# A change to a kernel

A Trainium2 kernel in Tile. Each change is traced through the code before it is run; then its result is given, and at the end why.

## The inputs

From the reference program:

~~~python
D_MODEL = 1024
BATCH = 1
SEQ = 1024
DEPTH = 2
N_MIXERS = 4
ROPE_THETA = 500000.0
Q_BLOCK = 128
LN_EPS = 1e-5
RMS_EPS = 1e-6
MAX_POS_OFFSET = 4096
DIFF_HEADS = 8
DIFF_HEAD_DIM = 64
FOX_HEADS = 16
FOX_HEAD_DIM = 64
MLA_HEADS = 16
MLA_NOPE = 64
MLA_ROPE = 32
MLA_V = 64
MLA_Q_RANK = 384
MLA_KV_RANK = 256
MOBA_HEADS = 16
MOBA_HEAD_DIM = 64
MOBA_BLOCK = 256
MOBA_TOPK = 3
MOBA_Q_CHUNK = 32
PARTIAL_ROT = 64 // 4
D_FF = 2816
CONV_WIDTH = 3
DEEPNORM_ALPHA = (2 * DEPTH) ** 0.25
DEEPNORM_BETA = (8 * DEPTH) ** -0.25
kernel_name = 'hybrid_interleaved_diff_fox_mla_moba_convffn'
~~~

The reference program's inputs, by name, type and shape:

~~~text
x: float32 [1, 1024, 1024]
positions: int32 [1, 1024]
diff_w_qkv: float32 [1, 1024, 3072]
diff_lambda_q1: float32 [1, 64]
diff_lambda_k1: float32 [1, 64]
diff_lambda_q2: float32 [1, 64]
diff_lambda_k2: float32 [1, 64]
diff_subln_g: float32 [1, 128]
diff_w_o: float32 [1, 1024, 1024]
fox_w_in: float32 [1, 1024, 3088]
fox_b_f: float32 [1, 16]
fox_w_o: float32 [1, 1024, 1024]
mla_w_down: float32 [0, 1024, 672]
mla_q_norm_g: float32 [0, 384]
mla_kv_norm_g: float32 [0, 256]
mla_w_uq: float32 [0, 384, 1536]
mla_w_ukv: float32 [0, 256, 2048]
mla_w_o: float32 [0, 1024, 1024]
moba_w_qkv: float32 [0, 1024, 3072]
moba_w_o: float32 [0, 1024, 1024]
ffn_w_in: float32 [2, 1024, 5632]
ffn_conv_w: float32 [2, 3, 2816]
ffn_conv_b: float32 [2, 2816]
ffn_w_out: float32 [2, 2816, 1024]
ln1_g: float32 [2, 1024]
ln1_b: float32 [2, 1024]
ln2_g: float32 [2, 1024]
ln2_b: float32 [2, 1024]
~~~

## The kernel

This version passes the check below. Parts that the changes do not touch are left out, as marked.

~~~python
import math
from contextlib import ExitStack
from functools import partial
import numpy as np
import concourse.bass as bass
from concourse import mybir
F32 = mybir.dt.float32
F32R = mybir.dt.float32r
BF16 = mybir.dt.bfloat16
I32 = mybir.dt.int32
AF = mybir.ActivationFunctionType
ALU = mybir.AluOpType
AX = mybir.AxisListType
PSUM = bass.MemoryType.PSUM
DRAM = bass.MemoryType.DRAM
P = 128
S = 1024
D = 1024
KT = D // P
NP = 8
FF = 2816
NF = FF // P
DH = 64
ALPHA = math.sqrt(2.0)
LN_EPS = 1e-5
RMS_EPS = 1e-6
LAM_INIT = 0.2
BIG = 3.0e38
ROPE_THETA = 500000.0
AHEAD = 6
EARLY = 8
D_EV, D_ROT, D_CUT, D_TV = 1, 9, 14, 1
LAG, VLAG, W_C = 1, 0, 2
FL = 1
TR = ((0, 1), (2, 3, 4), (5, 6, 7), ())
PIN = 1
D_MV = 2
WARM, EARLY0 = 11, 4
D_RD = 4
PSF, PSN, PN17 = (0,), 3, 0
PN1, PN2, PN3 = 256, 0, 256
PF = (0, 0, 0, 0)
S2, S3 = 1, 0
M7, G4 = 15, 8
ORDER = (0, 2, 1, 3)
T_ST, N_R, N_A = 2, 4, 6
X0_A, X0_B, X1 = 1, 2.5, 12
W_V, FRAC = 1, 0
POOL_SUMS = (1, 2, 5, 6, 7)
class Trunk:
    def __init__(self, ctx, tc, ins, out):
        self.tc, self.nc = tc, tc.nc
        self.i, self.out = ins, out
        pool = lambda **k: ctx.enter_context(tc.tile_pool(**k))
        self.cp = pool(name="const", bufs=1)
        self.xp = pool(name="act", bufs=16)
        self.wp = pool(name="wgt", bufs=3)
        self.qp = pool(name="qkv", bufs=7)
        self.tp = pool(name="tmp", bufs=4)
        self.pp = pool(name="prob", bufs=5)
        self.tt = pool(name="probT", bufs=3)
        self.lp = pool(name="bcast", bufs=2)
        self.sp = pool(name="small", bufs=8)
        self.ps = pool(name="psS", bufs=2, space=PSUM)
        self.pm = pool(name="psM", bufs=4, space=PSUM)
        self.dr = pool(name="scr", bufs=1, space=DRAM)
        self.nid = 0
    def nm(self, s):
        self.nid += 1
        return f"{s}_{self.nid}"
    def small(self, w=1, tag="sm", bufs=8):
        return self.sp.tile([P, w], F32, tag=f"{tag}{w}", name=self.nm(tag), bufs=bufs)
    def tmp(self, dt=F32, pool=None, tag="t", **k):
        return (pool or self.tp).tile([P, 1024], dt, tag=tag, name=self.nm(tag), **k)
    def split(self, hi, lo, src, scale=None):
        nc = self.nc
        nc.scalar.activation(hi, src, AF.Copy, scale=1.0 if scale is None else scale)
        if scale is None:
            nc.vector.tensor_tensor(lo, src, hi.bitcast(F32), op=ALU.subtract)
        else:
            nc.vector.scalar_tensor_tensor(
                lo, src, scale, hi.bitcast(F32), op0=ALU.mult, op1=ALU.subtract)
    def mm3(self, out, wh, wl, xh, xl, start, stop, onto=False):
        mm = partial(self.nc.tensor.matmul, skip_group_check=onto)
        mm(out, wh, xh, start=start, stop=False)
        mm(out, wh, xl, start=False, stop=False)
        mm(out, wl, xh, start=False, stop=stop)
    def weight(self, src):
        return self.cut(self.fetch(src))
    def fetch(self, src):
        st = self.wp.tile([P, 1024], F32, tag="wst", name=self.nm("wst"), bufs=2)
        self.nc.sync.dma_start(st, src)
        return st
    def cut(self, st, alt=None):
        if alt:
            wh, wl = alt
        else:
            wh = self.wp.tile([P, 1024], F32R, tag="wh", name=self.nm("wh"))
            wl = self.wp.tile([P, 1024], F32R, tag="wl", name=self.nm("wl"))
        self.split(wh, wl, st)
        return wh, wl
    def consts(self):
        nc, cp, i = self.nc, self.cp, self.i
        self.ident = cp.tile([P, P], F32, name="ident")
        nc.sync.dma_start(self.ident, i["ident"])
        mask = self.spare()[:, :P]
        nc.sync.dma_start(mask, i["mask"])
        self.mask = cp.tile([P, 1024], BF16, name="mask")
        nc.gpsimd.memset(self.mask[:, :1024 - P], 0.0)
        nc.vector.tensor_scalar(self.mask[:, 1024 - P:], mask, -1.0, None, op0=ALU.mult)
        self.qz = [[cp.tile([P, P], F32R, name=f"qz{h}{b}") for b in range(2)] for h in range(2)]
        for h in range(2):
            for t in self.qz[h]:
                nc.gpsimd.memset(t[64 - 64 * h:128 - 64 * h, :].bitcast(F32), 0.0)
        self.nz = [0, 0]
        self.ones = cp.tile([P, P], F32, name="ones")
        nc.vector.memset(self.ones, 1.0)
        self.cw, self.cb = [], []
        for l in range(2):
            cw = cp.tile([P, NF, 3], F32, name=f"cw{l}")
            cb = cp.tile([P, NF], F32, name=f"cb{l}")
            nc.sync.dma_start(cw, i["cw"][l])
            nc.sync.dma_start(cb, i["cb"][l])
            self.cw.append(cw)
            self.cb.append(cb)
        self.eps_rms = cp.tile([P, 1], F32, name="eps_rms")
        nc.vector.memset(self.eps_rms, RMS_EPS)
        self.eps_ln = cp.tile([P, 1], F32, name="eps_ln")
        nc.vector.memset(self.eps_ln, LN_EPS)
        self.gsub = cp.tile([P, 1], F32, name="gsub")
        nc.sync.dma_start(self.gsub, i["subln"])
        nc.vector.tensor_scalar(self.gsub, self.gsub, (1.0 - LAM_INIT) * -0.5 / P, None, op0=ALU.mult)
    def lam(self):
        nc = self.nc
        lv = self.spare()[:, :4 * DH].rearrange("p (a d) -> p a d", a=4)
        nc.sync.dma_start(lv, self.i["lam"].broadcast_to([P, 4, DH]))
        d = self.cp.tile([P, 2], F32, name="lamd")
        for j in range(2):
            nc.vector.tensor_tensor(lv[:, 2 * j], lv[:, 2 * j], lv[:, 2 * j + 1], op=ALU.mult)
            nc.vector.tensor_reduce(d[:, j:j + 1], lv[:, 2 * j], axis=AX.X, op=ALU.add)
        nc.scalar.activation(d, d, AF.Exp)
        self.nlam = self.cp.tile([P, 1], F32, name="nlam")
        nc.vector.tensor_tensor(self.nlam, d[:, 1:2], d[:, 0:1], op=ALU.subtract)
        nc.vector.tensor_scalar(self.nlam, self.nlam, -LAM_INIT, None, op0=ALU.add)
    def spare(self, dt=F32):
        return self.qp.tile([P, 1024], dt, tag="q1", name=self.nm("sp"))
    def rope_angles(self):
        nc, q = self.nc, self.nc.gpsimd
        rot = self.rot = self.cp.tile([P, 2], F32, name="rot")
        nc.scalar.dma_start(rot, self.i["rot"])
        pos = self.spare(I32)[:, :P]
        nc.scalar.dma_start(pos, self.i["pos"])
        a = self.spare()
        self.angles = [a[:, j * P:j * P + P] for j in range(4)]
        self.tab = a[:, 2 * P:4 * P]
        return pos
# ... lines 157 to 175 left out
    def rope_tables(self):
# ... lines 177 to 181 left out
        tab = self.lp.tile([P, 1024], F32, tag="lg", name="rope")
        turns = tab.rearrange("p (k s j) -> p s k j", s=2, j=P)
        self.cos, self.sin = turns[:, 0], turns[:, 1]
        dr = self.dr.tile([64, 1024], F32, name="rope")
# ... lines 186 to 193 left out
    def exp_table(self):
        nc = self.nc
        with self.tc.tile_critical():
            nc.scalar.preload_act_table_set("natural_log_exp_and_others")
            for t in self.angles[2:]:
                nc.scalar.copy(t[:, :1], t[:, :1])
    def xtile(self, which):
        return self.xp.tile([P, 512], F32R, tag=which, name=self.nm(which))
    def load_x(self, c, kts=range(0, KT, 2)):
        for kt in kts:
            st = self.tmp(pool=self.pp, tag="p")
            self.nc.sync.dma_start(
                st.rearrange("p (k n) -> p k n", k=2),
                self.i["xT"][:, kt:kt + 2, c * 512:c * 512 + 512])
            for j in range(2):
                h, l = self.xtile("xh"), self.xtile("xl")
                self.split(h, l, st[:, j * 512:j * 512 + 512])
                self.xh[kt + j, c], self.xl[kt + j, c] = h, l
    def dense_steps(self, ps, wh, wl, c, m=P):
        for kt in range(KT):
            self.mm3(ps, wh[:, kt * m:kt * m + m], wl[:, kt * m:kt * m + m],
                     self.xh[kt, c], self.xl[kt, c], kt == 0, kt == KT - 1)
            yield
    def dense(self, *a):
        for _ in self.dense_steps(*a):
            pass
    def mbank(self):
        return self.pm.tile([P, 512], F32, tag="m", name=self.nm("m"))
    def sbank(self):
        return self.ps.tile([P, 1024], F32, tag="s", name=self.nm("s"))
    def qtile(self, par):
        return self.qp.tile([P, 1024], F32R, tag=f"q{par}", name=self.nm("q"))
    def split_q(self, par, src, lo, scale, sl):
        x, y = par
        self.split(x[:, sl], lo, src, scale)
        return x[:, sl], y[:, sl], lo
    def move_q(self, x, y, lo, l):
        dma = lambda d, s: self.nc.sync.dma_start(d.bitcast(F32), s.bitcast(F32))
        if l == 0:
            dma(y[64:128], x[64:128])
            dma(x[64:128], lo[0:64])
            dma(y[0:64], lo[64:128])
        else:
            dma(y[0:64], x[64:128])
            dma(x[64:128], lo[0:64])
            dma(y[64:128], lo[64:128])
    def split_k(self, par, src, sl):
        a, b, lo = [t[:, sl] for t in par[:3]]
        self.split(a, lo, src)
        return (a, b, lo, par[3][:, sl] if len(par) > 3 else None)
    def move_k(self, a, b, lo, lo1):
        dma = lambda d, s: self.nc.sync.dma_start(d.bitcast(F32), s.bitcast(F32))
        dma(b[0:64], a[64:128])
        dma(b[64:128], a[64:128])
        dma(a[64:128], a[0:64])
        if lo1 is not None:
            dma(lo1[0:64], lo[64:128])
    def after(self, n, fn, *args):
        self.queue.append([n, partial(fn, *args)])
    def later(self, fn, *args):
        if self.fill is None:
            fn(*args)
        else:
            self.after(D_MV, fn, *args)
    def step(self):
        next(self.fill, None)
        self.pulse()
    def pulse(self):
        for e in self.queue:
            e[0] -= 1
        due = [e for e in self.queue if e[0] <= 0]
        self.queue = [e for e in self.queue if e[0] > 0]
        for e in due:
            e[1]()
    def ahead(self, i):
        if i < len(self.slabs):
            self.stage[i] = self.fetch(self.slabs[i])
    def ready(self, i):
        if i < len(self.slabs):
            self.w[i] = self.cut(self.stage.pop(i))
    def first_loads(self, pos):
        nc = self.nc
        st = [self.wp.tile([P, 1024], F32, tag="wst", name=self.nm("wst"), bufs=2) for _ in range(2)]
        for s in range(2):
            self.w[s] = [self.wp.tile([P, 1024], F32R, tag=t, name=self.nm(t)) for t in ("wh", "wl")]
# ... lines 279 to 289 left out
    def warm(self):
        nc = self.nc
        w = self.spare(BF16)[:, :512]
        nc.vector.memset(w, 0.0)
        ps = self.mbank()
        for _ in range(WARM):
            nc.tensor.matmul(ps, w[:, :P], w, start=True, stop=True)
# ... lines 297 to 379 left out
    def result(self, l, s, c, ps, dst, t):
        sl = slice(c * 512, c * 512 + 512)
        if dst is not None:
            self.nc.scalar.activation(dst[:, sl], ps, AF.Copy, scale=-DH ** -0.5 if s == 0 else 1.0)
        elif s == 0:
            lo = self.tp.tile([P, 512], F32R, tag="sq", name=self.nm("ql"), bufs=1)
            self.later(self.move_q, *self.split_q(t[:2], ps, lo, -DH ** -0.5, sl), l)
        else:
            self.later(self.move_k, *self.split_k((*t[2:5], t[7]), ps, sl))
    def halves(self, dst, t, c):
        sl = slice(c * 512, c * 512 + 512)
        q, k = dst[0][:, sl], dst[1][:, sl]
        self.later(self.move_q, *self.split_q(t[:2], q, q.bitcast(F32R), None, sl), 0)
        self.later(self.move_k, *self.split_k(t[2:5], k, sl))
    def gather(self, dst, r, c, other=None):
        if "t" not in r:
            r["t"] = self.tmp()
        t = r["t"][:, c * 512:c * 512 + 512]
        for j, x in enumerate(dst[:2]):
            q = other if other and j else self.nc.sync
            for h in range(2):
                rows = 64 * j + 32 * h
                n = slice(c * 512 + h * 256, c * 512 + h * 256 + 256)
                q.dma_start(t[rows:rows + 32, :256], x[48:80, n])
                for y in range(2):
                    q.dma_start(t[rows + y:rows + 32:2, 256:], x[49 - y:80:2, n])
    def turn(self, dst, r, c):
        nc = self.nc
        t = r["t"][:, c * 512:c * 512 + 512]
        r1, r2 = [x.rearrange("p (k j) -> p k j", j=P) for x in (t[:, :256], t[:, 256:])]
        cs = slice(2 * c, 2 * c + 2)
        nc.vector.tensor_tensor(r2, r2, self.sin[:, cs], op=ALU.mult)
        nc.vector.tensor_tensor(r1, r1, self.cos[:, cs], op=ALU.mult)
        nc.vector.tensor_tensor(r2, r2, r1, op=ALU.add)
        for j, x in enumerate(dst[:2]):
            for h in range(2):
                rows = 64 * j + 32 * h
                nc.sync.dma_start(x[48:80, c * 512 + h * 256:c * 512 + h * 256 + 256], t[rows:rows + 32, 256:])
    def turn_v(self, l, g, vf, va, vb, wait=False):
        tb = self.mbank()
        for j in range(4):
            self.nc.tensor.transpose(tb[:, j * P:j * P + P],
                                     vf[:, (4 * g + j) * P:(4 * g + j + 1) * P], self.ident)
        if wait:
            self.after(D_TV, self.cut_v, l, g, tb, va, vb)
        else:
            self.cut_v(l, g, tb, va, vb)
    def cut_v(self, l, g, tb, va, vb):
        if l == 0:
            self.split(va[:, g * 512:g * 512 + 512], vb[:, g * 512:g * 512 + 512], tb)
        else:
            t3 = tb.rearrange("p (k d) -> p k d", k=4)
            v3 = [t.rearrange("p (k d) -> p k d", k=8)[:, 4 * g:4 * g + 4] for t in (va, vb)]
            for h in range(2):
                self.split(v3[h][:, :, 64 * h:64 * h + 64],
                           v3[h][:, :, 64 - 64 * h:128 - 64 * h], t3[:, :, 64 * h:64 * h + 64])
    def scores(self, q, kd, kl, h, qt, l):
# ... lines 437 to 444 left out
        for c in range((ln + 511) // 512):
            ks = slice(c * 512, min(ln, c * 512 + 512))
            nc.tensor.matmul(sb[:, ks], q[:, qt * P:qt * P + P], kd[:, ks], start=True, stop=False)
            nc.tensor.matmul(sb[:, ks], qz[:m], kl[:m, ks], start=False, stop=True)
        return sb, ln
    def top(self, sb, ln):
        mn = self.small(tag="nm")
        self.nc.vector.tensor_tensor_reduce(sb[:, :ln], sb[:, :ln], self.mask[:, 1024 - ln:], 1.0, BIG,
                                            ALU.add, ALU.min, mn)
        return mn
    def groups(self, p):
        return ((0, 4), (4, 8)) if p < NP - 1 else ((0, 4), (4, 6), (6, 8))
    def diff_jobs(self, p, t):
        jobs = []
        for q0, q1 in self.groups(p):
            pts = []
            for qt in range(q0, q1):
                pr = {}
                jobs += [(qt, partial(self.diff_scores, p, t, qt, j, pr, pts)) for j in range(2)]
            jobs[-1] += (Values(self, 0, p, q0, q1, pts, t),)
        return jobs
    def ptile(self, l, p, h, qt):
        if l == 0:
            src = "tttp" "pppt" if p == NP - 1 else "hlpp" "pppp"
        elif p < NP - 1:
            src = ("hlpp" "pptp", "pthl" "pptp")[h]
        else:
            src = ("ttpp" "pptp", "ttpp" "tptp")[h]
        k = src[qt]
        if k in "hl":
            return self.tmp(pool=self.wp, tag="w" + k)
        return self.tmp() if k == "t" else self.tmp(pool=self.pp, tag="p")
    def diff_scores(self, p, t, qt, j, pr, pts):
# ... lines 478 to 480 left out
        yield
        pt = self.tmp(pool=self.wp, tag="wst", bufs=2) if j else self.ptile(0, p, 0, qt)
        nc.scalar.activation(pt[:, :ln], sb[:, :ln], AF.Exp, bias=mn, scale=-1.0, accum_out=lsum)
        yield
        rs = self.small(tag="rs")
        nc.vector.reciprocal(rs, lsum)
        if j == 0:
            nc.vector.tensor_scalar(pt[:, :ln], pt[:, :ln], rs, None, op0=ALU.mult)
            pr["p"] = pt
        else:
            p0 = pr["p"][:, :ln]
            nc.vector.tensor_tensor(rs, rs, self.nlam, op=ALU.mult)
            nc.vector.scalar_tensor_tensor(p0, pt[:, :ln], rs, p0, op0=ALU.mult, op1=ALU.add)
            pts.append(pr["p"])
        yield
    def of_tile(self, p):
        if p not in self.ofs:
            self.ofs[p] = self.otile()
        return self.ofs[p]
    def diff_values(self, of, ob, q0, q1):
        nc, w = self.nc, (q1 - q0) * P
        osl = of[:, q0 * P:q1 * P]
        nc.scalar.copy(osl, ob[:, :w])
        rd = self.tp.tile([P, 512], F32, tag="sq", name=self.nm("sq"), bufs=1)[:, :w]
        nc.scalar.activation(rd, osl, AF.Square)
        for _ in range(1 + FL):
            yield
        ms = self.mbank()[:, :w]
        nc.tensor.matmul(ms, self.ones, rd, start=True, stop=True)
        nc.scalar.activation(rd, ms, AF.Ln, scale=1.0 / P, bias=self.eps_rms)
        nc.scalar.activation(rd, rd, AF.Exp, scale=-0.5)
        nc.vector.scalar_tensor_tensor(ms, ms, P * RMS_EPS, rd, op0=ALU.add, op1=ALU.mult)
        nc.vector.scalar_tensor_tensor(osl, osl, self.gsub, rd, op0=ALU.mult, op1=ALU.mult)
        nc.vector.tensor_tensor(ms, ms, rd, op=ALU.mult)
        nc.vector.scalar_tensor_tensor(osl, ms, -3.0 * P, osl, op0=ALU.add, op1=ALU.mult)
    def otile(self):
        return self.tp.tile([P, 1024], F32, tag="of", name=self.nm("of"), bufs=1)
    def gate_logits(self, c):
        nc = self.nc
        if c == 0:
            st = self.tmp()[:, :P]
            nc.sync.dma_start(st, self.i["wf"])
            self.wf = [self.cp.tile([P, 128], F32R, name=f"wf{j}") for j in range(2)]
            self.split(*self.wf, st)
            self.bf = self.cp.tile([16, 1], F32, name="bf")
            nc.sync.dma_start(self.bf, self.i["bf"])
            self.z = self.tmp()
            self.zd = self.dr.tile([16, 1024], F32, name="zd")
            self.tri = self.cp.tile([P, P], F32, name="tri")
# ... lines 530 to 536 left out
    def forget_gates(self):
        nc = self.nc
        nc.sync.dma_start(self.zd, self.z[:16])
        w = self.tmp(pool=self.pp, tag="p")
        z, e, u, l, c = [w[:, j * P:j * P + P] for j in range(5)]
        nc.sync.dma_start(z, self.zd.rearrange("h (b t) -> (h b) t", t=P))
        nc.vector.scalar_tensor_tensor(u, z, -1.0, z, op0=ALU.mult, op1=ALU.max)
        nc.scalar.activation(e, u, AF.Exp, scale=-1.0)
        nc.vector.tensor_scalar(u, e, 2.0, None, op0=ALU.add)
        nc.vector.reciprocal(u, u)
        nc.vector.tensor_tensor(e, e, u, op=ALU.mult)
        nc.vector.tensor_tensor(u, e, e, op=ALU.mult)
        nc.vector.tensor_scalar(l, u, 1.0 / 17, None, op0=ALU.mult)
        for k in (15, 13, 11, 9, 7, 5, 3, 1):
            nc.vector.scalar_tensor_tensor(l, l, 1.0 / k, u if k > 1 else e, op0=ALU.add, op1=ALU.mult)
        nc.vector.tensor_scalar(z, z, 0.0, None, op0=ALU.min)
        nc.vector.scalar_tensor_tensor(l, l, -2.0, z, op0=ALU.mult, op1=ALU.add)
        nc.vector.tensor_tensor_scan(c, self.ones, l, 0.0, op0=ALU.mult, op1=ALU.add)
        self.c, self.cw8 = c, w
    def forget_sums(self):
        nc, c = self.nc, self.c
        tb = self.mbank()
        nc.tensor.matmul(tb[:, 0:1], self.tri, c[:, P - 1:P], start=True, stop=True)
        nc.vector.tensor_scalar(c, c, tb[:, 0:1], None, op0=ALU.add)
        self.cd = self.dr.tile([2, 16, 1024], F32, name="cd")
        w = self.cw8
        hl = [w[:, j * P:j * P + P].bitcast(F32R) for j in (5, 6)]
        self.split(*hl, c)
        for j in range(2):
            nc.sync.dma_start(self.cd[j].rearrange("h (b t) -> (h b) t", t=P), hl[j].bitcast(F32))
    def load_c(self, p, t):
        for h in range(2):
            self.nc.sync.dma_start(t[(4, 7)[h]][64:66, :].bitcast(F32), self.cd[:, 2 * p + h, :])
    def fox_jobs(self, p, t):
        jobs = []
        for q0, q1 in self.groups(p):
            for h in range(2):
                pts = []
                jobs += [(qt, partial(self.fox_scores, p, h, t, qt, pts)) for qt in range(q0, q1)]
                jobs[-1] += (Values(self, 1, p, q0, q1, pts, t, h),)
        return jobs
    def fox_scores(self, p, h, t, qt, pts):
# ... lines 579 to 581 left out
        yield
        pt = self.ptile(1, p, h, qt)
        nc.scalar.activation(pt[:, :ln], sb[:, :ln], AF.Exp, bias=mn, scale=-1.0, accum_out=lsum)
        yield
        rs = self.small(tag="rs")
        nc.vector.reciprocal(rs, lsum)
        nc.vector.tensor_scalar(pt[:, :ln], pt[:, :ln], rs, None, op0=ALU.mult)
        pts.append(pt)
        yield
    def fox_values(self, of, ob, q0, q1, h):
        r, w = 64 * h, (q1 - q0) * P
        osl = of[r:r + 64, q0 * P:q1 * P]
        self.nc.scalar.copy(osl, ob[64 - r:128 - r, :w])
        yield
        self.nc.vector.tensor_tensor(osl, ob[r:r + 64, :w], osl, op=ALU.add)
    def attention(self, l):
        nc = self.nc
        self.od = self.dr.tile([NP, P, 1024], F32, name=f"od{l}")
        tiles = lambda p: [self.qtile((p + l) % 2) for _ in range(7)] + (
            [self.lp.tile([P, 1024], F32R, tag="lg", name=self.nm("kl"))] if l else [])
        self.slabs = [self.i[f"w{l}"][s * NP + p] for p in range(NP) for s in range(3)]
        self.slabs += [self.i[f"wo{l}"][k] for k in range(8)]
        self.w, self.stage, self.queue = {}, {}, []
# ... lines 605 to 611 left out
        self.first_pair(l, cur) if l else self.first_pair_rotary(cur)
        live, values = [], []
        for p in range(NP):
            nxt = tiles(p + 1) if p < NP - 1 else None
            if nxt is not None:
                self.fill, n = self.project(l, p + 1, nxt), 48
            else:
# ... lines 619 to 628 left out
            def steps(goal):
                nonlocal done
                while done < min(goal - 0.5, n):
                    self.step()
                    done += 1
            for job in jobs:
                live, values = self.tick(live, values, job)
                w = job[0] + 1 + W_C - (W_V * self.coming(values) if l == 0 else 0)
                acc += w
                goal = base + (n - base) * acc / total
                steps(done + (goal - done) * FRAC)
                values = self.tock(values)
                steps(goal)
            while done < n:
# ... lines 643 to 646 left out
        self.fill, n = self.out_late(l), 12
        while live or values:
            live, values = self.tick(live, values, None)
            values = self.tock(values)
            for _ in range(min(n, T_ST)):
                self.step()
                n -= 1
        for _ in range(n):
            self.step()
        self.load_o(7, self.ofs[NP - 1])
        for _ in self.fill:
            self.pulse()
    def tick(self, live, values, job):
        ready = []
        if job is not None:
            g = job[1]()
            next(g)
            live = live + [[g, 0, job[2] if len(job) > 2 else None]]
        for v in values:
            v.products()
        for v in values:
            v.evacuate()
        keep = []
        for e in live:
            e[1] += 1
            if e[1] == 1 + LAG:
                next(e[0])
            elif e[1] == 2 + LAG:
                next(e[0])
            if e[1] == 2 + LAG + VLAG:
                if e[2] is not None:
                    ready.append(e[2])
            else:
                keep.append(e)
        return keep, values + ready
    def coming(self, values):
        n = sum(v.left() for v in values)
        return min(n, 1 if values and values[0].l == 0 else 2)
    def tock(self, values):
        n = 1 if values and values[0].l == 0 else 2
        for v in values:
            n -= v.turn(n)
        for v in values:
            v.finish()
        return [v for v in values if not v.over]
    def accumulate(self, acc, ps, alpha):
        if alpha is None:
            self.nc.vector.tensor_tensor(acc, ps, acc, op=ALU.add)
        else:
            self.nc.vector.scalar_tensor_tensor(acc, acc, alpha, ps, op0=ALU.mult, op1=ALU.add)
    def fetch_o(self, l, k):
        t = self.lp.tile([P, 1024], F32, tag="lg", name=self.nm("og")) if l == 0 and k < 2 else self.tmp()
        self.nc.sync.dma_start(t, self.od[k])
        self.og[k] = t
    def load_o(self, k, src=None, cs=(0, 1)):
        src = self.og[k] if src is None else src
        for c in cs:
            self.oh[k, c], self.ol[k, c] = self.xtile("xh"), self.xtile("xl")
            self.split(self.oh[k, c], self.ol[k, c], src[:, c * 512:c * 512 + 512])
    def o_lhs(self, k, tt):
        ts = slice(tt % 4 * P, tt % 4 * P + P)
        return self.oh[k, tt // 4][:, ts], self.ol[k, tt // 4][:, ts]
    def acc_tiles(self, l, src):
        acc = []
        for tt in range(8):
            a = self.qp.tile([P, 1024], F32, tag=f"q{self.own}", name=self.nm("acc")) if tt < 7 else \
                self.tmp(pool=self.pp, tag="p")
            self.nc.sync.dma_start(a, src[tt])
            acc.append(a)
        return acc
    def accumulate(self, tt, n, ps, alpha, norm=None):
        a = self.acc[tt][:, n * 512:n * 512 + 512]
        self.nc.vector.scalar_tensor_tensor(
            a, a, alpha, ps, op0=ALU.mult, op1=ALU.add,
            **({} if norm is None else {"accum_out": norm.sums[:, tt, n:n + 1]}))
    def out_mm(self, ps, k, tt, n, first, last):
        wh, wl = self.w[24 + k]
        ns = slice(n * 512, n * 512 + 512)
        self.mm3(ps, *self.o_lhs(k, tt), wh[:, ns], wl[:, ns], k == first, k == last)
    def out_ahead(self, l, c):
        if c == 0:
            self.oh, self.ol, self.og = {}, {}, {}
            self.fetch_o(l, 0)
            self.after(8, self.load_o, 0, None, (0,))
        else:
            self.ahead(25)
            self.after(3, self.load_o, 0, None, (1,))
            self.after(4, self.fetch_o, l, 1)
            self.after(6, self.ready, 25)
            self.after(8, self.load_o, 1)
# ... lines 737 to 761 left out
    def out_late(self, l):
# ... lines 763 to 768 left out
        def finished(tt, n, ps):
            self.after(1, self.accumulate, tt, n, ps, 1.0, norm)
            if n:
                st = []
                self.after(2, lambda: st.append(norm.stats(tt)))
                self.after(N_R, lambda: norm.root(st[0]))
                self.after(N_A, lambda: norm.apply(st[0], tt))
        for k in range(4, 7):
# ... lines 777 to 779 left out
            if k == 4:
                self.w[31] = self.cut(self.stage.pop(31), [
                    self.tt.tile([P, 1024], F32R, tag="pt", name=self.nm("wa")) for _ in range(2)])
        for (tt, n), ps in bank.items():
# ... lines 784 to 786 left out
        for tt in range(2, 8):
# ... lines 788 to 799 left out
        self.w.clear()
    def transposes(self, acc, c, kts=range(KT), pair=False):
        for kt in kts:
            tb = self.sbank()[:, :512] if pair else self.mbank()
            for j in range(4):
                self.nc.tensor.transpose(tb[:, j * P:j * P + P],
                                         acc[4 * c + j][:, kt * P:kt * P + P], self.ident)
            h, l = self.xtile("xh"), self.xtile("xl")
            self.split(h, l, tb)
            self.xh[kt, c], self.xl[kt, c] = h, l
    def turned(self, kt, c):
        tb = self.mbank()
        for j in range(4):
            self.nc.tensor.transpose(tb[:, j * P:j * P + P],
                                     self.acc[4 * c + j][:, kt * P:kt * P + P], self.ident)
        return tb
    def x_first(self, kt):
        tb = self.turned(kt, 0)
        if kt % 2 == 0:
            self.xf[kt] = self.tmp(pool=self.pp, tag="p")
        self.nc.scalar.copy(self.x_raw(kt), tb)
        self.x_split(1 + kt // 4, kt % 4, tb)
    def x_raw(self, kt):
        return self.xf[kt - kt % 2][:, kt % 2 * 512:kt % 2 * 512 + 512]
# ... lines 824 to 827 left out
        def t1(i):
            if i % 2 == 0:
                sums.append(self.tmp())
            sub(s1(i), self.turned(i, 1), self.x_raw(i))
            self.x_split(5, i, s1(i))
        def t2(i):
            tb = self.turned(i + 4, 1)
            sub(s1(i), tb, s1(i))
            self.x_split(3, i, tb)
        def t3(i):
            sub(self.x_raw(i), s1(i), self.x_raw(i))
            self.x_split(7, i, self.x_raw(i))
        def t4(i):
            sub(self.x_raw(i + 4), self.x_raw(i + 4), s1(i))
            self.x_split(4, i, self.x_raw(i + 4))
# ... lines 843 to 848 left out
    def x_split(self, m, i, src):
        if m in (1, 3, 5, 7):
            h, l = self.xtile("xh"), self.xtile("xl")
        else:
            par = self.own if m == 6 or (m == 4 and i < 3) else 1 - self.own
            hl = self.qtile(par)
            h, l = hl[:, :512], hl[:, 512:]
        self.split(h, l, src)
        self.x[m, i] = h, l
    def up_operand(self, g, u, m):
        lo, hi = slice(0, 512), slice(512, 1024)
        tt = self.nc.vector.tensor_tensor
# ... lines 861 to 870 left out
        hl = self.wp.tile([P, 1024], F32R, tag="wh" if self.flip else "wl", name=self.nm("wo"))
        self.split(hl[:, :512], hl[:, 512:], src)
        return hl
    def up_steps(self, l, acc):
# ... lines 875 to 882 left out
        def make(f, m):
            d = st.setdefault(f, {})
            if m == 1:
                d["wg"] = self.tmp(pool=self.tt, tag="pt") if f == 2 else \
                    self.wp.tile([P, 1024], F32, tag="wst", name=self.nm("wg"), bufs=2)
                nc.sync.dma_start(d["wg"], self.i["wi"][l, f])
            elif m == 5:
                d["wu"] = self.tmp()
                nc.sync.dma_start(d["wu"], self.i["wi"][l, NF + f])
            d[m, "w"] = self.up_operand(d["wg"], d.get("wu"), m)
# ... lines 893 to 910 left out
        def take(f, m):
# ... lines 912 to 914 left out
            if m == 1:
                d["g"] = self.qp.tile([P, 1024], F32, tag=f"q{1 - self.own}", name=self.nm("sg")) \
# ... lines 917 to 924 left out
        def takes(f, m):
            if f == 2 and m in (1, 2):
                return
            take(f, m)
            if (f, m) == (1, 4):
                take(2, 1)
            elif (f, m) == (2, 5):
                take(2, 2)
            if m == 4 and f > 1:
                self.gated(l, f, st.pop(f))
            elif f == 2 and m in (6, 3):
                self.gated(l, m == 3, st.pop(m == 3))
        return [([partial(make, *x)], partial(product, *x), partial(takes, *x)) for x in seq]
    def ffn(self, l):
        return Ffn(self, self.up_steps(l, self.acc), *self.down_steps(l))
# ... lines 940 to 958 left out
        last = f > NF - 3
        e = (self.tmp() if last else g)[:, :512]
        nc.vector.tensor_tensor(e, t[:, :512], t[:, 512:], op=ALU.add)
        def adds():
            for out, x in ((self.ad[k][:, 512:], t[:, 512:]), (self.sd["6"][k], t[:, 512:]), (self.sd["3"][k], e)):
                nc.gpsimd.dma_start(out, x, accum_op=ALU.add)
# ... lines 965 to 971 left out
    def down_steps(self, l):
        nc = self.nc
        H = NF // 2
# ... lines 975 to 981 left out
        last = {outs[m]: m for m in seq}
        at = {}
        def when(i, fn, *args):
            at.setdefault(i, []).append(partial(fn, *args))
# ... lines 986 to 988 left out
        def strip(name, dt=F32):
            nonlocal n_h
            n_h += 1
            return self.xp.tile([P, 512], dt, tag=("xl", "xh")[n_h % 2], name=self.nm(name))
        def load_a(m, k):
            a[m, k] = strip("ha")
            nc.sync.dma_start(a[m, k], self.sd[str(m)][k] if m in (3, 6, 7) else
                              self.ad[k + (0 if m in (1, 5) else H)][:, lo if m < 3 else hi])
        def load_b(n, k):
            def load(t, r):
                b[r, k] = t
                nc.sync.dma_start(t, w[(r // 10 - 1) * H + k][:, lo if r % 10 == 1 else hi])
            if n < 0 and k % 2 == 0:
                self.pair = self.wp.tile([P, 1024], F32, tag="wst", name=self.nm("wb"), bufs=2) if k % 4 else \
                    self.tmp(pool=self.tt, tag="pt")
            for r in ((11,), (12, 22), (22, 12), (21,), (21,))[n]:
                load(self.pair[:, k % 2 * 512:k % 2 * 512 + 512] if n < 0 else strip("wb"), r)
        def sub(dst, x, y):
            nc.vector.tensor_tensor(dst, x, y, op=ALU.subtract)
            return dst
        def minus(dst, x, y):
            nc.vector.scalar_tensor_tensor(dst, x, -1.0, y, op0=ALU.mult, op1=ALU.subtract)
            return dst
        def weights(m, k):
            if m == 5:
                return sub(b[12, k], b[11, k], b[12, k])
            if m == 6:
                return minus(b[11, k], b[12, k], b[22, k])
            if m == 7:
                return sub(b[12, k], b[22, k], b[12, k])
            if m == 4:
                return minus(b[21, k], b[21, k], b[11, k])
            return b[{1: 11, 2: 21, 3: 22}[m], k]
        ops = {}
        n_a = 0
        def make(m, k):
# ... lines 1025 to 1027 left out
            else:
                self.flip = not self.flip
                bt = self.wp.tile([P, 1024], F32R, tag="wh" if self.flip else "wl", name=self.nm("wo"))
                j = n_a % 6
                n_a += 1
                at = self.qtile(1 - self.own) if j == 0 else \
                    self.tp.tile([P, 1024], F32R, tag="of", name=self.nm("oa"), bufs=1) if j == 1 else \
                    self.pp.tile([P, 1024], F32R, tag="p", name=self.nm("oa"))
# ... lines 1036 to 1061 left out
        def drain(m, j):
            r, c = outs[m]
            t = acc[4 * r + j][:, c * 512:c * 512 + 512]
            nc.vector.scalar_tensor_tensor(
                t, t, ALPHA if first[r, c] == m else 1.0, banks[m][j], op0=ALU.mult, op1=ALU.subtract,
                **({"accum_out": self.norm2.sums[:, 4 * r + j, c:c + 1]} if last[r, c] == m else {}))
            if m == 4:
                st.append(self.norm2.stats(4 + j))
# ... lines 1070 to 1080 left out
        LEAD, G = 10, 2
        steps, start = [], 0
        for n, ms in enumerate(passes):
            g = G4 if n == 3 else G
            groups = [(k,) for k in range(H - g)] + [tuple(range(H - g, H))]
            for ks in groups:
                for j, m in enumerate(ms):
                    mk = [(m, k) for k in ks] if n in (0, 3) else \
                        [(x, k) for k in ks for x in ms[::-1]] if j == 0 else []
                    steps.append(([partial(make, *x) for x in mk], partial(product, m, ks),
                                  partial(drain, m, 3) if ks[-1] == H - 1 and m != 4 else None))
            for k in range(H):
                i = start + (min(len(ms) * k, len(ms) * len(groups) - 1) - LEAD if n < 3 else k - 10)
                for m in ms:
                    when(i, load_a, m, k)
                when(i, load_b, n, k)
# ... lines 1097 to 1099 left out
        def load_acc(tt):
            acc.append(self.qp.tile([P, 1024], F32, tag=f"q{self.own}", name=self.nm("acc")) if tt < 7 else
                       self.tmp(pool=self.pp, tag="p"))
            self.acc = acc
        def half(tt, c):
            cs = slice(c * 512, c * 512 + 512)
            nc.sync.dma_start(acc[tt][:, cs], self.hs[tt][:, cs])
        for tt in range(8):
# ... lines 1108 to 1110 left out
        def norm():
            self.norm2 = Norm(self, acc, "ln2", l)
# ... lines 1113 to 1117 left out
        for tt in range(4):
# ... lines 1119 to 1122 left out
    def run(self):
        dram = lambda n, k: self.dr.tile([k, P, 1024], F32, name=n)
        self.hd, self.hs = dram("hd", 8), dram("hs", 8)
        self.ad = [self.dr.tile([P, 1024], F32, name=f"ad{f}") for f in range(NF)]
        self.sd = {r: [self.dr.tile([P, 512], F32, name=f"sd{r}{k}") for k in range(NF // 2)] for r in "673"}
        self.resid = self.i["x"].rearrange("(t p) d -> t p d", p=P)
        for l in range(2):
            self.own = (NP + l) % 2
            self.attention(l)
            self.ff.run()
            self.resid = self.hd
class Values:
    def __init__(self, k, l, p, q0, q1, pts, t, h=0):
        self.k, self.l, self.p, self.pts, self.h = k, l, p, pts, h
        self.q0, self.q1, self.per = q0, q1, 4 // (q1 - q0)
        self.last = q1 == 8 and h == l
        self.v = t[5 + h:6 + h] if l else t[5:7]
        self.kp, self.tb, self.hl, self.ob, self.end, self.over = 0, [], [], None, None, False
    def left(self):
        return -((self.kp - self.q1) // self.per)
    def turn(self, n):
        m = 0
        while m < n and self.kp < self.q1:
            self.turn_one()
            m += 1
        return m
    def turn_one(self):
        k, nc = self.k, self.k.nc
        tb, w, parts = k.mbank(), 0, []
        for kt in range(self.kp, self.kp + self.per):
            first = max(self.q0, kt)
            parts.append((kt, w, (first - self.q0) * P))
            for q in range(first, self.q1):
                nc.tensor.transpose(tb[:, w:w + P], self.pts[q - self.q0][:, kt * P:kt * P + P], k.ident)
                w += P
        self.tb.append((tb, w, parts))
        self.kp += self.per
    def evacuate(self):
        k = self.k
        for tb, w, parts in self.tb:
            hl = k.tt.tile([P, 1024], F32R, tag="pt", name=k.nm("pt"))
            k.split(hl[:, :w], hl[:, 512:512 + w], tb[:, :w])
            self.hl.append((hl, parts))
        self.tb = []
    def products(self):
        k, mm, width = self.k, self.k.nc.tensor.matmul, (self.q1 - self.q0) * P
        if self.hl and self.ob is None:
            self.ob = k.mbank()
        for hl, parts in self.hl:
            for kt, col, q in parts:
                n = width - q
                o, vs = self.ob[:, q:width], slice(kt * P, kt * P + P)
                h, l = hl[:, col:col + n], hl[:, 512 + col:512 + col + n]
                first, last = kt == 0, kt == self.q1 - 1
                if self.l == 0:
                    k.mm3(o, self.v[0][:, vs], self.v[1][:, vs], h, l, first, last)
                else:
                    mm(o, self.v[0][:, vs], h, start=first, stop=False)
                    mm(o, self.v[0][:, vs], l, start=False, stop=last)
                if last:
                    a = k.of_tile(self.p), self.ob, self.q0, self.q1
                    self.end = k.diff_values(*a) if self.l == 0 else k.fox_values(*a, self.h)
                    self.ob = None
        self.hl = []
    def finish(self):
        if self.end is not None and next(self.end, True):
            self.over = True
            if self.last and self.p < NP - 1:
                self.k.nc.sync.dma_start(self.k.od[self.p], self.k.ofs.pop(self.p))
class Ffn:
    def __init__(self, k, up, down, at):
        self.k, self.steps, self.at, self.up = k, up + down, at, len(up)
        self.makes, self.first, self.made = [], [], 0
        for mk, _, _ in self.steps:
            self.first.append(len(self.makes))
            self.makes += mk
    def make(self, n):
        while self.made < min(len(self.makes), n):
            self.made += 1
            self.makes[self.made - 1]()
    def run(self):
        self.k.x_second()
        last = None
        for i, (_, run, after) in enumerate(self.steps):
            for fn in self.at.get(i - self.up, ()):
# ... lines 1208 to 1212 left out
            run()
            if last is not None:
                last()
            last = after
        if last is not None:
            last()
class Norm:
    def __init__(self, k, acc, which, l):
        self.k, self.acc, self.which, self.l = k, acc, which, l
        nc = k.nc
        self.sums = k.sp.tile([P, 8, 2], F32, tag="sums", name=k.nm("sums"), bufs=2)
        self.g, self.b = [k.lp.tile([P, 1024], F32, tag="lg", name=k.nm("lg")) for _ in range(2)]
        nc.sync.dma_start(self.g, k.i[f"{which}_g"][l:l + 1].broadcast_to([P, 1024]))
        nc.sync.dma_start(self.b, k.i[f"{which}_b"][l:l + 1].broadcast_to([P, 1024]))
        nc.scalar.activation(self.g, self.g, AF.Copy, scale=-0.5)
        self.final = which == "ln2" and l == 1
    def norm(self, tt):
        st = self.stats(tt)
        self.root(st)
        self.apply(st, tt)
    def tiles(self, t0, n=1):
        k = self.k
        return (t0, [k.small(tag="nm") for _ in range(n)],
                *[k.small(n, f"n{j}", 4 if n == 1 else 1) for j in range(3)])
    def stats(self, tt, st=None):
        k, nc = self.k, self.k.nc
        st = self.tiles(tt) if st is None else st
        j = tt - st[0]
        nm, v = st[1][j], st[2][:, j:j + 1]
        nc.vector.tensor_scalar(nm, self.sums[:, tt, 0:1], self.sums[:, tt, 1:2], -1.0 / D,
                                op0=ALU.add, op1=ALU.mult)
        junk = k.tp.tile([P, 1024], BF16, tag="sq", name=k.nm("junk"), bufs=1)
        nc.scalar.activation(junk, self.acc[tt], AF.Square, bias=nm, accum_out=v)
        return st
    def root(self, st):
        nc, (_, _, v, y, t) = self.k.nc, st
        nc.scalar.activation(y, v, AF.Ln, scale=1.0 / D, bias=self.k.eps_ln)
        nc.scalar.activation(y, y, AF.Exp, scale=-0.5)
        nc.vector.tensor_scalar(v, v, 1.0 / D, LN_EPS, op0=ALU.mult, op1=ALU.add)
        if v.shape[1] == 1:
            nc.vector.scalar_tensor_tensor(t, y, v, y, op0=ALU.mult, op1=ALU.mult)
        else:
            nc.vector.tensor_tensor(t, y, y, op=ALU.mult)
            nc.vector.tensor_tensor(t, t, v, op=ALU.mult)
        nc.vector.scalar_tensor_tensor(y, t, -3.0, y, op0=ALU.add, op1=ALU.mult)
    def apply(self, st, tt):
# ... lines 1259 to 1262 left out
        nm, y, t = st[1][tt - st[0]], st[3][:, j], st[4][:, j]
        n = (PN1 if tt < 7 else PN17) if self.which == "ln1" else PN2 if tt < 4 else PF[tt - 4] if self.final else PN3
        h0, h1 = slice(0, n), slice(n, 1024)
        if n:
            nc.vector.tensor_tensor(t, nm, y, op=ALU.mult)
            nc.scalar.activation(a[:, h0], a[:, h0], AF.Identity, scale=y, bias=t)
            nc.gpsimd.tensor_tensor(a[:, h0], a[:, h0], self.g[:, h0], op=ALU.mult)
        u = k.tmp(pool=k.tt, tag="pt") if self.final and tt > 3 else a
        nc.vector.scalar_tensor_tensor(u[:, h1], a[:, h1], nm, self.g[:, h1], op0=ALU.add, op1=ALU.mult)
        if n:
            nc.gpsimd.tensor_tensor(a[:, h0], a[:, h0], self.b[:, h0], op=ALU.add)
        parts = (slice(0, 512), slice(512, 1024)) if self.final and tt == 7 else (h1,)
        for ns in parts:
            nc.vector.scalar_tensor_tensor(a[:, ns], u[:, ns], y, self.b[:, ns], op0=ALU.mult, op1=ALU.add)
            if self.final:
                nc.sync.dma_start(dst[:, ns], a[:, ns])
        if not self.final or n:
            ns = h0 if self.final else slice(0, 1024)
            nc.sync.dma_start(dst[:, ns], a[:, ns])
def _layout(inputs):
# ... lines 1283 to 1285 left out
    pair = np.concatenate([head[0], 64 + head[1]])
    cols = (np.arange(NP)[:, None] * P + pair[None, :]).reshape(-1)
    def slabs(w):
        k, n = w.shape
        return np.ascontiguousarray(
            w.reshape(KT, P, n // P, P).transpose(2, 1, 0, 3).reshape(n // P, P, KT * P))
# ... lines 1292 to 1326 left out
def kernel(**inputs):
# ... lines 1328 to 1332 left out
    aps = {k: nc.dram_tensor(f"in_{k}", v.shape, mybir.dt.from_np(v.dtype), kind="ExternalInput").ap()
           for k, v in arrays.items()}
    out = nc.dram_tensor("out", (S, D), F32, kind="ExternalOutput").ap()
# ... lines 1336 to 1341 left out
~~~

## The check

Each version is built for the chip and then run in the instruction-level simulator with its race detector on. The run must end, and the outputs must be finite and agree with the reference within bounds. A version can fail by a data race, a semaphore race, a deadlock, NaN or inf, wrong values, a read of memory that it has not written, or a refusal by the build. The simulator fills memory that was never written with NaN and refuses most reads of bytes that still belong to an earlier tile. Tile gives a tile its slot at its first write; tiles of one tag take their slots in the order in which the code first writes them, while other ready work may be reordered; a deadlock over slots is found when the kernel is built.

## Change 1, to the kernel above

~~~diff
--- before.py
+++ after.py
@@ -113,8 +113,8 @@
             for t in self.qz[h]:
                 nc.gpsimd.memset(t[64 - 64 * h:128 - 64 * h, :].bitcast(F32), 0.0)
         self.nz = [0, 0]
-        self.ones = cp.tile([P, P], F32, name="ones")
-        nc.vector.memset(self.ones, 1.0)
+        self.ones = cp.tile([P, P], F32R, name="ones")
+        nc.vector.memset(self.ones.bitcast(F32), 1.0)
         self.cw, self.cb = [], []
         for l in range(2):
             cw = cp.tile([P, NF, 3], F32, name=f"cw{l}")
@@ -497,21 +497,32 @@
         if p not in self.ofs:
             self.ofs[p] = self.otile()
         return self.ofs[p]
-    def diff_values(self, of, ob, q0, q1):
+    def diff_values(self, of, ob, q0, q1, p):
         nc, w = self.nc, (q1 - q0) * P
         osl = of[:, q0 * P:q1 * P]
         nc.scalar.copy(osl, ob[:, :w])
-        rd = self.tp.tile([P, 512], F32, tag="sq", name=self.nm("sq"), bufs=1)[:, :w]
-        nc.scalar.activation(rd, osl, AF.Square)
+        sq = self.tp.tile([P, 512], F32, tag="sq", name=self.nm("sq"), bufs=1)[:, :w]
+        nc.scalar.activation(sq, osl, AF.Square)
+        last = p == NP - 1
+        if not last:
+            hl = self.lp.tile([P, 1024], F32R, tag="lg", name=self.nm("hl"))
+            h, l = hl[:, :w], hl[:, 512:512 + w]
+            self.split(h, l, sq)
         for _ in range(1 + FL):
             yield
         ms = self.mbank()[:, :w]
-        nc.tensor.matmul(ms, self.ones, rd, start=True, stop=True)
+        if last:
+            nc.tensor.matmul(ms, self.ones.bitcast(F32), sq, start=True, stop=True)
+            rd = self.tt.tile([P, 1024], F32, tag="pt", name=self.nm("rd"))[:, :w]
+        else:
+            nc.tensor.matmul(ms, self.ones, h, start=True, stop=False)
+            nc.tensor.matmul(ms, self.ones, l, start=False, stop=True)
+            rd = self.lp.tile([P, 1024], F32, tag="lg", name=self.nm("rd"))[:, :w]
         nc.scalar.activation(rd, ms, AF.Ln, scale=1.0 / P, bias=self.eps_rms)
         nc.scalar.activation(rd, rd, AF.Exp, scale=-0.5)
-        nc.vector.scalar_tensor_tensor(ms, ms, P * RMS_EPS, rd, op0=ALU.add, op1=ALU.mult)
+        nc.scalar.activation(sq, rd, AF.Square)
         nc.vector.scalar_tensor_tensor(osl, osl, self.gsub, rd, op0=ALU.mult, op1=ALU.mult)
-        nc.vector.tensor_tensor(ms, ms, rd, op=ALU.mult)
+        nc.vector.scalar_tensor_tensor(ms, ms, P * RMS_EPS, sq, op0=ALU.add, op1=ALU.mult)
         nc.vector.scalar_tensor_tensor(osl, ms, -3.0 * P, osl, op0=ALU.add, op1=ALU.mult)
     def otile(self):
         return self.tp.tile([P, 1024], F32, tag="of", name=self.nm("of"), bufs=1)
@@ -551,7 +562,7 @@
             nc.vector.scalar_tensor_tensor(l, l, 1.0 / k, u if k > 1 else e, op0=ALU.add, op1=ALU.mult)
         nc.vector.tensor_scalar(z, z, 0.0, None, op0=ALU.min)
         nc.vector.scalar_tensor_tensor(l, l, -2.0, z, op0=ALU.mult, op1=ALU.add)
-        nc.vector.tensor_tensor_scan(c, self.ones, l, 0.0, op0=ALU.mult, op1=ALU.add)
+        nc.vector.tensor_tensor_scan(c, self.ones.bitcast(F32), l, 0.0, op0=ALU.mult, op1=ALU.add)
         self.c, self.cw8 = c, w
     def forget_sums(self):
         nc, c = self.nc, self.c
@@ -665,7 +676,8 @@
         for v in values:
             v.products()
         for v in values:
-            v.evacuate()
+            if v.l == 0:
+                v.evacuate()
         keep = []
         for e in live:
             e[1] += 1
@@ -686,6 +698,9 @@
         n = 1 if values and values[0].l == 0 else 2
         for v in values:
             n -= v.turn(n)
+        for v in values:
+            if v.l:
+                v.evacuate()
         for v in values:
             v.finish()
         return [v for v in values if not v.over]
@@ -1181,7 +1196,7 @@
                     mm(o, self.v[0][:, vs], l, start=False, stop=last)
                 if last:
                     a = k.of_tile(self.p), self.ob, self.q0, self.q1
-                    self.end = k.diff_values(*a) if self.l == 0 else k.fox_values(*a, self.h)
+                    self.end = k.diff_values(*a, self.p) if self.l == 0 else k.fox_values(*a, self.h)
                     self.ob = None
         self.hl = []
     def finish(self):
~~~

### Trace

1. The diff, in order.
 - `consts`: `self.ones` becomes F32R [128,128], and its memset goes through a F32 bitcast.
 - `diff_values`: takes `p`. `rd` becomes `sq` (tag "sq", bufs 1). For p<7, `hl` (lp "lg", bufs 2) holds a split of the squares and two F32R matmuls form `ms`; the new `rd` is in "lg" as well. For p=7 the matmul stays F32 and `rd` is in tt "pt" (bufs 3). rd² goes to `sq` on ScalarE, and the correction becomes one Vector op.
 - `forget_gates`: the scan reads `self.ones.bitcast(F32)`.
 - `tick`/`tock`: for l=1, `evacuate` moves from `tick` to `tock`, after `turn`.
 - `products`: passes `self.p`.

2. `ones`. The memset writes all 128x128 words with 1.0, which a reduced-precision read represents exactly. `qz` tiles already take the same kind of bitcast memset on F32R. Printed readers of `ones` are two F32R matmuls, one bitcast matmul and one bitcast scan, so dtypes agree on each operand pair: `ones` with `h`/`l` (F32R), and the bitcast with `sq` (F32). A use in the left-out lines of `gate_logits` cannot be seen.

3. The split. `self.split(h, l, sq)` writes `h` on ScalarE and `l = sq - h` on VectorE. For w=512, `h` is columns 0:512 and `l` is 512:1024, both fully written. For p<7 `groups` gives only widths of 4 blocks, so w=512 always. Nothing unwritten is read. The sum h+l restores the squares nearly to fp32.

4. PSUM. `ms` is a whole "m" bank. The first matmul has start=True and the second start=False onto the same 512 columns and 128 partitions. By the Trainium skill's PSUM page the first clears the bank's bits and sets its own, so the second adds. No other group shares the bank, since each `mbank` tile fills 2 KiB. Ln then reads the bank behind both matmuls through the tile dependency.

5. The arithmetic. Old: ms' = (ms + P·eps)·rd, then ·rd. New: sq = rd², ms' = (ms + P·eps)·sq. These are the same up to rounding. The order of `osl` is kept: osl·gsub·rd, then (ms' − 3P)·osl. The overwrite of `sq` follows reads by the split (p<7) or by the matmul (p=7); Ln already depends on the matmuls, and the tile history orders the rest. Each Vector op has one PSUM tensor input at most, which the PSUM page permits.

6. Are two "lg" slots enough in layer 0? `rope_tables` takes one ("rope", read by `turn` up to pair 7's projection). `hl` takes the other. `rd` is first written by Ln, after both matmuls, which are the last readers of `hl`; its slot is free by then. So an ordinary pair works: rope and hl, then rope and rd.

7. What when `fetch_o` comes between `hl` and `rd`? Numbers for pair 6: job 7 attaches (0,4); with LAG=1, VLAG=0 it is ready in tick 9, turns in tocks 9 to 12, and its last products are in tick 14. `hl` is written in tock 14, `rd` in tock 16, which is pair 7's tock 0. `out_ahead` may fetch og0 and og1 in that stretch. `hl`'s slot is free after the matmuls and rope's after the last `turn`. `rd` waits for `load_o(0)` to read both halves.

8. Can that wait close a ring? `sq` is held until `rd` exists, so `split_q`'s `lo` (tag "sq") from `halves` waits. `load_o` needs xh/xl slots, freed by pair 7's projection matmuls. In layer 0 those results go by `activation` into `dst`, and `turn` uses `r["t"]`; neither writes "sq" nor waits on `halves` in the printed lines. V goes through `turn_v`, also without "sq". Hence og0 is released without `rd`. `project` and `out_early` are partly left out, so their tile order is not fully visible.

9. Pair 6's second group: ready in pair 7's tick 1, turns in tocks 1 to 8, products end in tick 10, `rd` in tock 12. `Norm` tiles (also "lg") belong with `out_late`, where `norm` is used, which begins after job 15. `hl` and `rd` precede them in order, so the long-held g and b do not stand before them as far as the printed lines go.

10. Pair 7 and "pt". The end groups reach `rd` in tocks 16, 19 and 24. `out_late` puts `w[31]` in two "pt" slots, held until k=7, which needs `ofs[7]`. One slot remains. An evacuated `hl` leaves it after its products, and those go to an `ob` that the group's first product opens. `rd` leaves it after the `osl` product, needing only `ms`. Each occupant is released without its successor, so serial use of one slot suffices. `ms` stays in its bank while `rd` waits for, say, tick 19's tile; that tile's product writes the `ob` already open. No cycle is found.

11. `rd` at p=7 is sliced `[:, :w]` with w=512 or 256; Ln writes it before every read. `sq` is also cut to w.

12. Layer 1's `evacuate`. Tock n: `turn` fills up to two banks, then the split writes up to two "pt" tiles; tick n+1 multiplies them, where earlier that was tick n+2. `self.tb` is emptied and `self.hl` appended once each. First trip: kp=0, `ob` is None, products open it with kt==0. Last trip: kt==q1-1 sets `end` in a tick, and the following `finish` advances `fox_values`. `products` empties `hl` before the next `tock`, so in code order at most two evacuated "pt" tiles wait for their products at a time.

13. Does layer 0 lose an evacuation? `if v.l == 0` in `tick` and `if v.l` in `tock` cover both layers exactly once, and `values` is drained before the layer ends. `coming` reads only kp, so pacing is unchanged.

14. Space. No new tag appears, and new tiles are at most 4 KiB per partition in tags that already hold such tiles. Growth is zero.

15. Weighing. No printed line gives an unordered access, an unwritten read or a wrong value. The riskiest new access is `rd` in "lg" against rope, og0 and og1; it is closed by `hl` being released at the `ms` matmuls and by `load_o` not depending on "sq". What remains is a slot deadlock through left-out lines. The forecast is a pass.

Verdict before the run: it passes the check (chance of passing: 77 in 100).

### Result

The version passed the check.

## Why change 1 passed

A near version deadlocked:

~~~text
DeadlockException: Deadlock detected!
Tile sq_187_1038 (needed by I-1041, InstActivation from kernel.py::77) is waiting for a slot of tag 'lg' of pool 'bcast' (bufs=2); all of that tag's slots are held by rope_262, sq_188_1039.
Tile p_264_1329 (needed by I-1330, InstActivation from kernel.py::483) is waiting for a slot of tag 'p' of pool 'prob' (bufs=5); all of that tag's slots are held by p_143_827, p_160_901, p_176_990, p_194_1082, p_248_1264.
Tile s_266_1341 (needed by I-1342, InstMatmult from kernel.py::447) is waiting for a slot of tag 's' of pool 'psS' (bufs=2); all of that tag's slots are held by s_252_1282, s_259_1313.
[cut]
~~~

From that version to this one:

~~~diff
--- before.py
+++ after.py
@@ -502,13 +502,10 @@
         osl = of[:, q0 * P:q1 * P]
         nc.scalar.copy(osl, ob[:, :w])
-        last = p + q0 // 4 >= NP - 1
-        if last:
-            sq = self.tt.tile([P, 1024], F32, tag="pt", name=self.nm("sq"))
-        else:
-            hl, sq = [self.lp.tile([P, 1024], d, tag="lg", name=self.nm("sq")) for d in (F32R, F32)]
+        sq = self.tp.tile([P, 512], F32, tag="sq", name=self.nm("sq"), bufs=1)[:, :w]
+        nc.scalar.activation(sq, osl, AF.Square)
+        last = p == NP - 1
+        if not last:
+            hl = self.lp.tile([P, 1024], F32R, tag="lg", name=self.nm("hl"))
             h, l = hl[:, :w], hl[:, 512:512 + w]
-        rd, sq = sq[:, :w], sq[:, 512:512 + w]
-        nc.scalar.activation(sq, osl, AF.Square)
-        if not last:
             self.split(h, l, sq)
         for _ in range(1 + FL):
@@ -517,7 +514,9 @@
         if last:
             nc.tensor.matmul(ms, self.ones.bitcast(F32), sq, start=True, stop=True)
+            rd = self.tt.tile([P, 1024], F32, tag="pt", name=self.nm("rd"))[:, :w]
         else:
             nc.tensor.matmul(ms, self.ones, h, start=True, stop=False)
             nc.tensor.matmul(ms, self.ones, l, start=False, stop=True)
+            rd = self.lp.tile([P, 1024], F32, tag="lg", name=self.nm("rd"))[:, :w]
         nc.scalar.activation(rd, ms, AF.Ln, scale=1.0 / P, bias=self.eps_rms)
         nc.scalar.activation(rd, rd, AF.Exp, scale=-0.5)
~~~

The riskiest place is tag "lg" (two slots) in layer 0, where the rope table already holds one slot because `turn` still reads `self.cos` and `self.sin`.

In this version `h` and `l` share the single tile `hl`. The two F32R matmuls into `ms` are its last readers. `rd` is a separate "lg" tile, first written by the Ln after them. The squares sit in tag "sq", so a pair needs one "lg" slot beside rope at a time.

The near version took both `hl` and `sq` from "lg". The Square wrote the second, `sq_188_1039`, first. The split at I-1041 then needed `sq_187_1038`, while the message gives the slots to `rope_262` and `sq_188_1039`. The split reads that tile of squares, and `rd` was its first half, so it could not be released before the split ran. Rope's release likely lay behind work stalled in turn, as the waiting "p" and "s" tiles suggest; the call sites of `turn` are left out.

The deciding rule comes from the code and the message: tiles of one tag that must live together may not outnumber its free slots. The near version gives no program, so nothing reaches a chip.

The trace in hindsight. The forecast was right. Step 6 decided it: "rope and hl, then rope and rd". Its tick counts in steps 7, 9, 10 and 12 recount correctly. Step 8 is false where it says "`split_q`'s `lo` (tag "sq") from `halves` waits": `halves` passes `q.bitcast(F32R)` as `lo`, and only `result` allocates a "sq" tile there, when `dst` is None and s is 0. The fault did not carry, since that step still found that the release of og0 does not wait on "sq". Steps 7 and 8 rested on left-out lines of `out_early` and `project`, step 9 on the unseen place where `Norm` is built, and step 10 on `out_late`. The pass settles their doubts about a slot ring, and step 2's about an unseen reader of `ones`, as far as the build and simulator go.

To carry over. When a change adds tiles to a tag with few slots, count the tiles that one instruction needs together, add any long-lived holder such as a table, and check that the last reader of each does not wait for the first write of the next.
